# A change to a kernel

A Trainium2 kernel in raw Bass. Each change is traced through the code before it is run; then its result is given, and at the end why.

## The inputs

From the reference program:

~~~python
D_MODEL = 1024
BATCH = 1
SEQ = 128
DEPTH = 2
DEC_BATCH = 1
DEC_SEQ = 128
PAST_LEN = 128
GRID_W = 64
N_EVEN = (DEPTH + 1) // 2
N_ODD = DEPTH // 2
POOL_WINDOWS = (2, 4, 8, 16)
POOL_GROUPS = 4
POOL_GROUP_DIM = D_MODEL // 8
POOL_DIM = POOL_GROUPS * POOL_GROUP_DIM
HEAD_DIM = 64
N_Q_HEADS = (D_MODEL // 2) // HEAD_DIM
N_KV_HEADS = 2
Q_PER_KV = N_Q_HEADS // N_KV_HEADS
Q_DIM = N_Q_HEADS * HEAD_DIM
KV_DIM = N_KV_HEADS * HEAD_DIM
ATTN_WINDOW = 128
ATTN_BLOCK = 128
ATTN_SCALE = HEAD_DIM ** -0.5
ROPE_BASE = 10000.0
ROPE_AXIS_DIM = HEAD_DIM // 2
IN_AB = POOL_DIM + Q_DIM + 2 * KV_DIM
MIX_AB = POOL_DIM + Q_DIM
CONV_DIM = D_MODEL
CONV_WIDTH = 31
N_GROUPS = 4
EXPERTS_PER_GROUP = 4
N_EXPERTS = N_GROUPS * EXPERTS_PER_GROUP
TOP_K_IN_GROUP = 2
EXPERT_HIDDEN = D_MODEL // 2
EPS = 1e-6
NEG_BIG = -1e30
kernel_name = "hybrid_pool_swa_conformer_hmoe_dit_step"
~~~

The reference program's inputs, by name, type and shape:

~~~text
x_prompt: float32 [1, 128, 1024]
x_sample: float32 [1, 128, 1024]
cache_k: float32 [1, 1, 128, 2, 64]
cache_v: float32 [1, 1, 128, 2, 64]
c: float32 [1, 1024]
c_ctx: float32 [1024]
w_ada: float32 [2, 1024, 6144]
b_ada: float32 [2, 6144]
norm_mix_g: float32 [2, 1024]
norm_ffn_g: float32 [2, 1024]
w_in_ab: float32 [1, 1024, 1280]
pool_w: float32 [1, 4, 128, 128]
pool_scale: float32 [1, 512]
attn_sink: float32 [1, 8]
w_out_ab: float32 [1, 1024, 1024]
conv_w1: float32 [1, 1024, 2048]
conv_b1: float32 [1, 2048]
conv_dw: float32 [1, 31, 1024]
conv_dw_b: float32 [1, 1024]
conv_ln_g: float32 [1, 1024]
conv_ln_b: float32 [1, 1024]
conv_w2: float32 [1, 1024, 1024]
conv_b2: float32 [1, 1024]
router_grp: float32 [2, 1024, 4]
router_exp: float32 [2, 4, 1024, 4]
moe_w1: float32 [2, 16, 1024, 512]
moe_w3: float32 [2, 16, 1024, 512]
moe_w2: float32 [2, 16, 512, 1024]
final_g: float32 [1024]
~~~

## The kernel

This version passes the check below. Parts that the changes do not touch are left out, as marked.

~~~python
from contextlib import ExitStack
import numpy as np
import concourse.bass as bass
from concourse import mybir
P = 128
ALU = mybir.AluOpType
ACT = mybir.ActivationFunctionType
F32 = mybir.dt.float32
AX = mybir.AxisListType
D = 1024
DC = D // P
TG = 128
NT = 2 * TG
HD = 64
NH = 8
NE = 16
FF = 512
FC = FF // P
EPS = 1e-6
SCALE = HD ** -0.5
TAPS = 31
HALF = TAPS // 2
UL = TG + 2 * HALF
WINDOWS = (2, 4, 8, 16)
APAD = 8
AL = TG + 2 * APAD
PE_CHUNKS = (6, 7)
DVE_CHUNKS = ((0, 1, 2), (3, 4, 5))
UNROLL = 10
DIAGS = 16
BLOCK = 8
SLOTS = 6
PAIRS = NE // 2
CAP = 64
LIMITS = (CAP + 0.5, 2 * CAP + 0.5)
TW = 512
C_ID, C_ROT, C_COS, C_SIN, C_CNT, C_SEL, C_IOTA, C_UPPER = 0, 128, 256, 384, 512, 1024, 1036, 1164
C_W = 1292
V_NMIX, V_NFFN, V_FIN, V_CB1, V_DWB, V_LNG, V_LNB, V_CB2, V_PSC, V_CCTX, V_C = (
    0, 16, 32, 40, 56, 64, 72, 80, 88, 92, 100)
V_ROWS = 108
def ada_keys(l, *parts):
    return [("ada", l, 2 * p + h) for p in parts for h in range(2)]
ADA_SCALE_0, ADA_SHIFT_0 = ada_keys(0, 1), ada_keys(0, 0)
ADA_PROJ_0 = ada_keys(0, 2, 3)
ADA_SOFTMAX_0 = ada_keys(0, 4)
ADA_ROOT = (ada_keys(0, 5), ada_keys(1, 5))
ADA_ROUTE_0 = ada_keys(1, 0, 1)
ADA_CONV = ada_keys(1, 2, 3, 4)
ADA_GROUPS = (ADA_SCALE_0, ADA_SHIFT_0, ADA_PROJ_0, ADA_SOFTMAX_0, ADA_ROOT[0], ADA_ROUTE_0, ADA_CONV, ADA_ROOT[1])
ADA = {key: n for n, keys in enumerate(ADA_GROUPS) for key in keys}
ADA_MOST = max(len(keys) for keys in ADA_GROUPS)
def weight_stream():
    moe = lambda l: [(k, l, 2 * i + u) for i in range(PAIRS) for k in ("w1", "w3", "w2") for u in range(2)]
    return (ADA_SCALE_0 + ADA_SHIFT_0 + [("in", 0, n) for n in range(3)] + ADA_PROJ_0 + ADA_SOFTMAX_0
            + [("out", 0, n) for n in range(2)] + ADA_ROOT[0] + ADA_ROUTE_0 + moe(0)
            + [("cw1", 1, n) for n in (0, 2, 1, 3)] + ADA_CONV
            + [("cw2", 1, n) for n in range(2)] + ADA_ROOT[1] + moe(1))
STREAM = weight_stream()
TILE = {key: n for n, key in enumerate(STREAM)}
def backbone(nc, x_prompt, x_sample, cache_k, cache_v, c, c_ctx, w_ada, b_ada, norm_mix_g, norm_ffn_g,
# ... lines 62 to 64 left out
    with ExitStack() as ctx:
        def sb(name, shape, dt=F32):
            return ctx.enter_context(nc.sbuf_tensor(name, shape, dt))
        def sem(name):
            return ctx.enter_context(nc.semaphore(name))
        ps = ctx.enter_context(nc.psum_tensor("ps", [P, 8, 512], F32))
# ... lines 71 to 84 left out
        hT = sb("hT", [P, DC, NT])
        sq = sb("sq", [P, DC, NT])
        vec = sb("vec", [P, V_ROWS])
        bias = sb("bias", [P, 2, 48])
        dw = sb("dw", [P, DC, TAPS])
        wr = sb("wr", [P, 2, DC, 20])
        sinkrow = sb("sinkrow", [1, NH])
# ... lines 92 to 120 left out
        work = sb("work", [P, 6144])
        rows_v = work[0:V_ROWS, 0:P]
        rows_b = work[0:96, P:2 * P]
        rows_r = work[0:80, 2 * P:6 * P]
        rows_dw = work[0:TAPS, 6 * P:6 * P + D]
        probs = work[:, 0:3072].rearrange("p (n k) -> p n k", k=TG)
        probsT = work[:, 3072:6144].rearrange("p (n k) -> p n k", k=TG)
        upad = work[:, 0:DC * 2 * UL].rearrange("p (c g t) -> p c g t", c=DC, g=2)
        conv = work[:, 2560:2560 + DC * NT].rearrange("p (c t) -> p c t", c=DC)
        pick = work[:, 0:2 * P].rearrange("p (g j) -> p g j", g=2)
        pick_gate = work[:, 2 * P:4 * P].rearrange("p (g j) -> p g j", g=2)
# ... lines 132 to 188 left out
        y_done = [sem(f"y_done{n}") for n in range(4)]
        s_dve = sem("s_dve")
        s_act = sem("s_act")
        s_pool = sem("s_pool")
        qkv_done = sem("qkv_done")
        a_ready = sem("a_ready")
        qraw_ready = sem("qraw_ready")
        rot_done = sem("rot_done")
        qk_ready = sem("qk_ready")
        kv_ready = sem("kv_ready")
        scores_done = sem("scores_done")
        nmax_ready = sem("nmax_ready")
        exp_ready = sem("exp_ready")
        probs_ready = sem("probs_ready")
        pt_done = sem("pt_done")
        pt_ready = sem("pt_ready")
        pv_done = sem("pv_done")
        pooled_ready = sem("pooled_ready")
        pool_done = sem("pool_done")
        mix_ready = sem("mix_ready")
        glu_done = sem("glu_done")
        sig_ready = sem("sig_ready")
        u_ready = sem("u_ready")
        value_ready = sem("value_ready")
        gated_u_ready = sem("gated_u_ready")
        tap_done = sem("tap_done")
        conv_ready = sem("conv_ready")
        mean_done = sem("mean_done")
        mean_ready = sem("mean_ready")
        cent_ready = sem("cent_ready")
        csq_ready = sem("csq_ready")
        var_done = sem("var_done")
        croot_ready = sem("croot_ready")
        cn_ready = sem("cn_ready")
        cs_ready = sem("cs_ready")
        yb_ready = sem("yb_ready")
        route_done = sem("route_done")
        gexp_in = sem("gexp_in")
        gexp_out = sem("gexp_out")
        gate_ready = sem("gate_ready")
        mask_ready = sem("mask_ready")
        rank_done = sem("rank_done")
        htok_done = sem("htok_done")
        htok_ready = sem("htok_ready")
        pick_ready = [sem(f"pick_ready_round{r}") for r in range(2)]
        spread_done = [sem(f"spread_done_round{r}") for r in range(2)]
        spread_ready = [sem(f"spread_ready_round{r}") for r in range(2)]
        gather_done = [sem(f"gather_done_round{r}") for r in range(2)]
        hsel_lo = [sem(f"hsel_lo_round{r}") for r in range(2)]
# ... lines 238 to 259 left out
        def wtile(key):
            w = ring[:, TILE[key] % SLOTS, :]
            return w.rearrange("p (k n) -> p k n", k=FC if key[0] == "w2" else DC)
        def landed(eng, key):
            n = TILE[key]
            eng.wait_ge(slot_full[n % SLOTS], 16 * (n // SLOTS + 1))
        def used(eng, key):
            eng.wait_ge(tiles_used, TILE[key] + 1)
        def product(eng, done, kind, l, k):
            if k % 4 < 2:
                eng.wait_ge(done, k // 4 + 1)
            else:
                used(eng, (kind, l, k // 4))
        SOURCE = {
# ... lines 274 to 279 left out
        LAST_IN = ("in", 0, 2)
        block = ctx.enter_context(nc.Block())
        @block.sync
        def _(sp):
            def load(key):
                n = TILE[key]
                src = SOURCE[key[0]](key[1], key[2])
                width = src.shape[1]
                dst = ring[:, n % SLOTS, 0:DC * width].rearrange("p (k n) -> p k n", k=DC)
                if n >= SLOTS:
                    sp.wait_ge(tiles_used, n - SLOTS + 1)
                sp.dma_start(dst, src.rearrange("(k p) n -> p k n", p=P)).then_inc(slot_full[n % SLOTS], 16)
            for g, x in enumerate((x_prompt, x_sample)):
                sp.dma_start(xtok[:, g, :], x[0]).then_inc(s_x, 16)
            sp.wait_ge(small_issued, 2)
            for key in STREAM[:TILE["w1", 0, 0]]:
                load(key)
            def load_experts(l):
                first = TILE["w1", l, 0]
                with sp.Fori(0, PAIRS) as i:
                    for j, w in enumerate((moe_w1, moe_w3, moe_w2)):
                        for u in range(2):
                            n = first + 2 * j + u
                            k = FC if j == 2 else DC
                            dst = ring[:, n % SLOTS, :].rearrange("p (k n) -> p k n", k=k)
                            src = w[l, bass.ds(i * 2 + u, 1)].rearrange("o (k p) n -> p (o k) n", p=P)
                            sp.wait_ge(tiles_used, i * 6 + (n - SLOTS + 1))
                            sp.dma_start(dst, src).then_inc(slot_full[n % SLOTS], 16)
            load_experts(0)
            for key in STREAM[TILE["w2", 0, NE - 1] + 1:TILE["w1", 1, 0]]:
                load(key)
            load_experts(1)
            for g, y in enumerate((y_prompt, y_sample)):
                sp.wait_ge(out_ready[g], 2)
                sp.dma_start(y[0], xtok[:, g, :]).then_inc(s_out, 16)
            sp.wait_ge(s_out, 64)
        @block.tensor
        def _(pe):
            def mm(out, lhsT, rhs, start=True, stop=True):
                return nc.tensor.matmul(out, lhsT, rhs, start=start, stop=stop, skip_group_check=True)
            def ada_rows(keys, j):
                landed(pe, keys[j])
                w = wtile(keys[j])
                if j == 0 and ADA[keys[0]]:
                    pe.wait_ge(part_ready, ADA[keys[0]])
                at = 2 * (ADA_MOST - 1 - j)
                for k in range(DC):
                    q = 32 * (k % 4)
                    last = mm(ps_part[q:q + 32, :], csil[:, k, at:at + 32], w[:, k, :], j == 0 and k < 4, True)
                last.then_inc(tiles_used, 1)
            def ada_turn(keys):
                n, a, b = ADA[keys[0]], keys[0][2], keys[-1][2] + 1
                pe.wait_ge(part_ready, n + 1)
                for m in range(4):
                    last = mm(ps_ada4[:, m, a:b, :], part[:, n % 2, m * P:(m + 1) * P], sel[:, 0:2 * (b - a)])
                last.then_inc(mod_done, 1)
            def ada(keys):
                for j in range(len(keys)):
                    ada_rows(keys, j)
                ada_turn(keys)
            def column_sums(dst, src, ready, count, done):
                for k in range(DC):
                    pe.wait_ge(ready, count(k))
                    last = mm(dst, ones[:, :], src[:, k, :], k == 0, k == DC - 1)
                last.then_inc(done, 1)
            def norm_sum(n, k):
                pe.wait_ge(sq_ready[n], k + 1)
                last = mm(ps_norm, ones[:, :], sq[:, k, :], k == 0, k == DC - 1)
                if k == DC - 1:
                    last.then_inc(ss_done[n], 1)
            def norm_sums(n, start=0):
                for k in range(start, DC):
                    norm_sum(n, k)
# ... lines 353 to 379 left out
            def project(key, out, ready=None):
                landed(pe, key)
                w = wtile(key)
                for m in range(4):
                    for k in range(DC):
                        if ready is not None and m == 0:
                            pe.wait_ge(ready, k + 1)
                        last = mm(out(m), w[:, k, m * P:(m + 1) * P], hT[:, k, :], k == 0, k == DC - 1)
                last.then_inc(tiles_used, 1)
# ... lines 389 to 466 left out
            def moe(l, n):
# ... lines 468 to 498 left out
                with pe.Fori(0, PAIRS) as i:
                    n = i + l * PAIRS
                    def tile_landed(j):
                        pe.wait_ge(slot_full[tiles[j] % SLOTS], i * 16 + 16 * (tiles[j] // SLOTS + 1))
                    way = pe.value_load(path[0:1, bass.ds(i, 1)], min_val=0, max_val=2)
                    def compact(r, last_round):
                        pe.wait_ge(pick_ready[r], n + (l + 1 if r == 0 else 1))
                        for g in range(2):
                            last = nc.tensor.transpose(ps[:, 7, g * TG:(g + 1) * TG], pick_gate[:, g, :], ident)
# ... lines 508 to 514 left out
                        for w, bank, j in ((w1, 6, 0), (w3, 7, 2)):
                            tile_landed(j)
                            tile_landed(j + 1)
                            if j == 0:
                                pe.wait_ge(hsel_lo[r], n + 1)
                            else:
                                pe.wait_ge(spread_ready[r], n + 1)
                            for k in range(DC):
# ... lines 523 to 606 left out
            moe(0, 1)
            norm_sums(2)
            for h in range(2):
                for half, j in ((0, 0), (1, 2)):
                    key = ("cw1", 1, h + j)
                    landed(pe, key)
                    w = wtile(key)
                    for m in range(4):
                        b = (4 * h + m) % 6
                        if half == 0 and 4 * h + m >= 6:
                            pe.wait_ge(u_ready, 4 * h + m - 5)
                        for k in range(DC):
                            if h == 0 and half == 0 and m == 0:
                                pe.wait_ge(h_ready[2], k + 1)
                            last = mm(ps[:, b, half * NT:(half + 1) * NT], w[:, k, m * P:(m + 1) * P],
                                      hT[:, k, :], k == 0, k == DC - 1)
                        if half and m < 3:
                            last.then_inc(glu_done, 1)
                    last.then_inc(tiles_used, 1)
            pe.wait_ge(mod_taken, 6)
            for n in range(len(PE_CHUNKS) * (TAPS + 1)):
                j, t = divmod(n, TAPS + 1)
                k = PE_CHUNKS[j]
                if t == 0:
                    pe.wait_ge(gated_u_ready, j + 1)
                    pe.wait_ge(u_ready, 4)
                pe.wait_ge(diag_ready, n + 1)
                rows = upad[:, k, :, t:t + TG] if t < TAPS else ones[:, 0:1].unsqueeze(2).to_broadcast([P, 2, TG])
                last = mm(ps[:, 2 + j, 0:NT], diag[:, n % DIAGS, :], rows, t == 0, t == TAPS)
                last.then_inc(diag_used if t < TAPS else dconv_done, 1)
                b = n // BLOCK
                if n % BLOCK == BLOCK - 1 and b <= len(ADA_CONV):
                    if b < len(ADA_CONV):
                        ada_rows(ADA_CONV, b)
                    else:
                        ada_turn(ADA_CONV)
            pe.wait_ge(conv_ready, 1)
            pe.wait_ge(dconv_ready, len(PE_CHUNKS))
            column_sums(ps[:, 5, 0:NT], conv, conv_ready, lambda k: 1, mean_done)
            column_sums(ps[:, 4, 0:NT], sq, csq_ready, lambda k: k + 1, var_done)
            for n in range(2):
                key = ("cw2", 1, n)
                landed(pe, key)
                w = wtile(key)
                for m in range(4):
                    for k in range(DC):
                        if n == 0 and m == 0:
                            pe.wait_ge(cs_ready, k + 1)
                        last = mm(psx[:, 4 * n + m, :], w[:, k, m * P:(m + 1) * P], hT[:, k, :],
                                  k == 0, k == DC - 1)
                    if m == 1:
                        last.then_inc(y_done[2], 1)
                    if 4 * n + m == DC - 2:
                        for k in range(DC // 2):
                            norm_sum(3, k)
                last.then_inc(tiles_used, 1)
            norm_sums(3, DC // 2)
            moe(1, 3)
            norm_sums(4)
            pe.wait_ge(hpre_ready[4], DC)
            for g in range(2):
                for k in range(DC):
# ... lines 669 to 672 left out
        def _(act):
            def vrow(at, src):
                n = src.shape[0] // P
                act.dma_start(rows_v[at:at + n, :], src.rearrange("(r p) -> r p", p=P)).then_inc(s_rows, 16)
# ... lines 677 to 692 left out
            act.wait_ge(s_fill, 1)
            nc.scalar.activation(csil[:, :, 2 * ADA_MOST - 2:2 * ADA_MOST].rearrange("p k g -> p g k"), vec[:, V_CCTX:V_CCTX + 2 * DC].rearrange("p (g k) -> p g k", g=2),
                                 ACT.Silu).then_inc(s_csil, 1)
            def squares(n, start, stop):
                for k in range(start, stop):
                    act.wait_ge(x_ready[n], k + 1)
                    nc.scalar.activation(sq[:, k, :], xT[:, k, :], ACT.Square).then_inc(sq_ready[n], 1)
            def norm_act(n, shift, meanwhile=None, start=0):
                squares(n, start, DC)
                act.wait_ge(ss_done[n], 1)
                nc.scalar.activation(root[:, :], ps_norm, ACT.Sqrt, bias=eps[:, 0:1],
                                     scale=1.0 / D).then_inc(root_ready[n], 1)
                if meanwhile is not None:
                    meanwhile()
# ... lines 707 to 710 left out
                for k in range(DC):
                    act.wait_ge(hpre_ready[n], k + 1)
                    for g in range(2):
                        last = nc.scalar.activation(hT[:, k, g * TG:(g + 1) * TG], hT[:, k, g * TG:(g + 1) * TG],
                                                    ACT.Identity, bias=mod[:, shift[0], shift[1] + k, g:g + 1])
                    last.then_inc(h_ready[n], 1)
            def take_part(keys):
                n = ADA[keys[0]]
                used(act, keys[-1])
                if n >= 2:
                    act.wait_ge(mod_done, n - 1)
                nc.scalar.activation(part[:, n % 2, :], ps_part, ACT.Copy).then_inc(part_ready, 1)
            def take_first_parts():
                take_part(ADA_SCALE_0)
                take_part(ADA_SHIFT_0)
# ... lines 726 to 729 left out
            nc.scalar.activation(apad[:, :, :, APAD:APAD + TG],
                                 psx[:, 0:4, :].rearrange("p c (g t) -> p c g t", g=2), ACT.Copy).then_inc(a_ready, 1)
            act.wait_ge(qkv_done, 1)
            nc.scalar.activation(kvctx[:, :], ps[:, 5, 0:2 * P], ACT.Copy).then_inc(kv_ready, 1)
            act.wait_ge(kv_ready, 1)
            act.dma_start(state_k[0, 0].rearrange("t h d -> t (h d)"), kvctx[:, 0:P]).then_inc(s_out, 16)
# ... lines 736 to 738 left out
            for h in range(NH):
                nc.scalar.activation(probs[:, h, :], ps[:, h // 4, (h % 4) * P:(h % 4 + 1) * P], ACT.Exp,
                                     bias=nmax[:, 0, h:h + 1], scale=SCALE,
                                     accum_out=rsum[:, 0, h:h + 1]).then_inc(exp_ready, 1)
            for h in range(NH):
                nc.scalar.activation(probs[:, 8 + 2 * h:10 + 2 * h, :],
                                     ps[:, 2 + h // 2, (h % 2) * NT:(h % 2 + 1) * NT].rearrange(
                                         "p (s k) -> p s k", s=2), ACT.Exp,
                                     bias=nmax[:, 1, h:h + 1], scale=SCALE,
                                     accum_out=rsum[:, 1, h:h + 1]).then_inc(exp_ready, 1)
            act.wait_ge(nmax_ready, 2)
            nc.scalar.activation(esink[:, :, :], esink[:, :, :], ACT.Exp).then_inc(exp_ready, 1)
            take_part(ADA_SOFTMAX_0)
            for b in (1, 3, 5):
                act.wait_ge(pt_done, b + 1)
                nc.scalar.activation(probsT[:, 4 * b:4 * b + 4, :], ps[:, b, :], ACT.Copy).then_inc(pt_ready, 1)
            act.wait_ge(pv_done, 1)
            nc.scalar.activation(mixT[:, 4:8, :], psx[:, 0:4, :], ACT.Copy).then_inc(mix_ready, 1)
            norm_act(1, (0, 24), lambda: take_part(ADA_ROOT[0]))
            def moe_act(l):
                for b in range(4):
                    act.wait_ge(htok_done, 4 * l + b + 1)
                    nc.scalar.activation(htok[:, b // 2, (b % 2) * 512:(b % 2 + 1) * 512], ps[:, b, :],
                                         ACT.Copy).then_inc(htok_ready, 1)
                act.wait_ge(gexp_in, l + 1)
                nc.scalar.activation(rs[:, 2:4, :], rs[:, 0:2, :], ACT.Exp).then_inc(gexp_out, 1)
# ... lines 765 to 769 left out
                with act.Fori(0, PAIRS) as i:
                    n = i + l * PAIRS
                    way = act.value_load(path[0:1, bass.ds(i, 1)], min_val=0, max_val=2)
                    def compact(r, last_round):
                        act.wait_ge(gather_done[r], n * 2 + 1)
                        nc.scalar.activation(hsel[:, 0:4, :], ps[:, 4, :].rearrange("p (k j) -> p k j", k=4),
                                             ACT.Copy).then_inc(hsel_lo[r], 1)
                        act.wait_ge(hid_done[r], n * 2 + 1)
                        nc.scalar.activation(sil, ps[:, 6, :], ACT.Silu).then_inc(sil_ready[r], 1)
                        act.wait_ge(turn_done[r], n * 2 + 1)
                        nc.scalar.activation(hidT[:, 0:2, :], ps[:, 6, 0:2 * P].rearrange("p (f j) -> p f j", f=2),
                                             ACT.Copy).then_inc(hidT_lo[r], 1)
                        act.wait_ge(ysel_done[r], n * 2 + 1)
                        nc.scalar.activation(ysel[:, 0:512], ps[:, 4, :], ACT.Copy).then_inc(ysel_lo[r], 1)
                    with act.If(way == 0):
                        compact(0, True)
# ... lines 786 to 794 left out
                            act.sem_inc(dense_sil_ready, 2 * FC)
                        with act.Else():
                            for u in range(2):
                                for m in range(FC):
                                    act.wait_ge(dense_done, n * 2 * FC + (FC * u + m + 1))
                                    if u:
                                        act.wait_ge(dense_act_ready, n * 2 * FC + (m + 1))
                                    nc.scalar.activation(dense_sil[:, m, :], ps[:, 4 + m, 0:NT],
                                                         ACT.Silu).then_inc(dense_sil_ready, 1)
                            for r in range(2):
                                act.sem_inc(hsel_lo[r], 1)
                                act.sem_inc(sil_ready[r], 1)
                                act.sem_inc(hidT_lo[r], 1)
                                act.sem_inc(ysel_lo[r], 1)
            moe_act(0)
            norm_act(2, (1, 0))
            def sigmoids(a, b):
                for m in range(a, b):
                    if m % 4 == 3:
                        used(act, ("cw1", 1, 2 + m // 4))
                    else:
                        act.wait_ge(glu_done, 3 * (m // 4) + m % 4 + 1)
                    nc.scalar.activation(sq[:, m, :], ps[:, m % 6, NT:2 * NT], ACT.Sigmoid,
                                         bias=vec[:, V_CB1 + DC + m:V_CB1 + DC + m + 1]).then_inc(sig_ready, 1)
                    if m in PE_CHUNKS:
                        act.wait_ge(u_ready, 1)
                        nc.scalar.activation(upad[:, m, :, HALF:HALF + TG],
                                             ps[:, m % 6, 0:NT].rearrange("p (g t) -> p g t", g=2), ACT.Identity,
                                             bias=vec[:, V_CB1 + m:V_CB1 + m + 1]).then_inc(value_ready, 1)
            def diagonals(b):
                for n in range(b * BLOCK, (b + 1) * BLOCK):
                    j, t = divmod(n, TAPS + 1)
                    k = PE_CHUNKS[j]
                    if n >= DIAGS:
                        before = n - DIAGS
                        if before % (TAPS + 1) == TAPS:
                            act.wait_ge(dconv_done, before // (TAPS + 1) + 1)
                        else:
                            act.wait_ge(diag_used, before - before // (TAPS + 1) + 1)
                    tap = dw[:, k, t:t + 1] if t < TAPS else vec[:, V_DWB + k:V_DWB + k + 1]
                    nc.scalar.activation(diag[:, n % DIAGS, :], ident, ACT.Copy, scale=tap).then_inc(diag_ready, 1)
            blocks = len(PE_CHUNKS) * (TAPS + 1) // BLOCK
            sigmoids(0, 4)
            diagonals(0)
            diagonals(1)
            sigmoids(4, DC)
            for b in range(blocks):
                if b == len(ADA_CONV):
                    take_part(ADA_CONV)
                if b + 2 < blocks:
                    diagonals(b + 2)
            for j, k in enumerate(PE_CHUNKS):
                act.wait_ge(dconv_done, j + 1)
                nc.scalar.activation(conv[:, k, :], ps[:, 2 + j, 0:NT], ACT.Copy).then_inc(dconv_ready, 1)
            act.wait_ge(mean_done, 1)
            nc.scalar.activation(mean[:, :], ps[:, 5, 0:NT], ACT.Copy, scale=1.0 / D).then_inc(mean_ready, 1)
            for k in range(DC):
                act.wait_ge(cent_ready, k + 1)
                nc.scalar.activation(sq[:, k, :], conv[:, k, :], ACT.Square).then_inc(csq_ready, 1)
            act.wait_ge(var_done, 1)
            nc.scalar.activation(root[:, :], ps[:, 4, 0:NT], ACT.Sqrt, bias=eps[:, 0:1],
                                 scale=1.0 / D).then_inc(croot_ready, 1)
            for k in range(DC):
                act.wait_ge(cn_ready, k + 1)
                nc.scalar.activation(hT[:, k, :], conv[:, k, :], ACT.Silu, bias=vec[:, V_LNB + k:V_LNB + k + 1],
                                     scale=vec[:, V_LNG + k:V_LNG + k + 1]).then_inc(cs_ready, 1)
            for k in range(DC):
                if k == DC // 2 + 1:
                    squares(3, 0, DC // 2)
                product(act, y_done[2], "cw2", 1, k)
                nc.scalar.activation(sq[:, k, :], psx[:, k, :], ACT.Identity,
                                     bias=vec[:, V_CB2 + k:V_CB2 + k + 1]).then_inc(yb_ready, 1)
            norm_act(3, (1, 24), lambda: take_part(ADA_ROOT[1]), start=DC // 2)
            moe_act(1)
            norm_act(4, None)
            for g in range(2):
                act.wait_ge(out_t, g + 1)
                nc.scalar.activation(xtok[:, g, 0:512], ps[:, 2 * g, :], ACT.Copy).then_inc(out_ready[g], 1)
        @block.gpsimd
        def _(pool):
            def vrow(at, src):
                n = src.shape[0] // P
                pool.dma_start(rows_v[at:at + n, :], src.rearrange("(r p) -> r p", p=P)).then_inc(s_rows_conv, 16)
            vrow(V_CB1, conv_b1[0])
            vrow(V_DWB, conv_dw_b[0])
            vrow(V_LNG, conv_ln_g[0])
            vrow(V_LNB, conv_ln_b[0])
            vrow(V_CB2, conv_b2[0])
            vrow(V_PSC, pool_scale[0])
            pool.dma_start(rows_dw[:, :], conv_dw[0]).then_inc(s_rows_conv, 16)
            pool.dma_start(cktok[:, :], cache_k[0, 0].rearrange("t h d -> t (h d)")).then_inc(s_kv, 16)
            pool.dma_start(cvtok[:, :], cache_v[0, 0].rearrange("t h d -> t (h d)")).then_inc(s_kv, 16)
            pool.dma_start(poolw[:, :, :], pool_w[0].rearrange("g c d -> c g d")).then_inc(s_kv, 16)
            pool.sem_inc(small_issued, 1)
            nc.gpsimd.memset(csil[:, :, :], 0.0).then_inc(s_fill, 1)
            nc.gpsimd.memset(ones[:, :], 1.0)
            nc.gpsimd.memset(eps[:, :], EPS)
            nc.gpsimd.memset(gate[:, :, :], 0.0)
            nc.gpsimd.memset(slot[:, :, :], -1.0)
            nc.gpsimd.memset(zrow[:, :], 0.0).then_inc(s_fill, 1)
            nc.gpsimd.memset(apad[:, :, :, :], 0.0).then_inc(s_fill, 1)
            pool.wait_ge(a_ready, 1)
            src, at = apad, 0
            for n in range(4):
                step = 1 << n
                length = AL - 2 * step + 1
                dst = asum[:, n % 2]
                nc.gpsimd.tensor_tensor(dst[:, n:4, :, 0:length], src[:, n:4, :, 0:length],
                                        src[:, n:4, :, step:step + length], ALU.add).then_inc(s_pool, 1)
                pool.wait_ge(s_pool, 3 * n + 1)
                lo = APAD - WINDOWS[n] // 2
                nc.gpsimd.tensor_tensor(mean4[:, :, :], dst[:, n, :, lo:lo + TG],
                                        icnt[:, n:n + 1, :].to_broadcast([P, 2, TG]), ALU.mult).then_inc(s_pool, 1)
                pool.wait_ge(s_pool, 3 * n + 2)
                last = nc.gpsimd.tensor_tensor(apad[:, n, :, APAD:APAD + TG], mean4[:, :, :],
                                               apad[:, n, :, APAD:APAD + TG], ALU.subtract).then_inc(s_pool, 1)
                pool.wait_ge(s_pool, 3 * n + 3)
                src = dst
            pool.sem_inc(pooled_ready, 1)
            for j, k in enumerate(PE_CHUNKS):
                pool.wait_ge(value_ready, j + 1)
                rows = upad[:, k, :, HALF:HALF + TG]
                nc.gpsimd.tensor_tensor(rows, rows, sq[:, k, :].rearrange("p (g t) -> p g t", g=2),
                                        ALU.mult).then_inc(gated_u_ready, 1)
        @block.vector
        def _(dve):
            chain = [0]
            V = nc.vector
            def link(ins):
                chain[0] += 1
                ins.then_inc(s_dve, 1)
                dve.wait_ge(s_dve, chain[0])
            def take_mod(l, p0, p1):
                dve.wait_ge(mod_done, ADA["ada", l, 2 * p1 - 1] + 1)
                a, b = 8 * p0, 8 * p1
                link(V.tensor_tensor(mod[:, l, a:b, :], ps_ada[:, a:b, :],
                                     bias[:, l, a:b].unsqueeze(2).to_broadcast([P, b - a, 2]), ALU.add))
                for which, p, v in ((0, 1, V_NMIX), (1, 4, V_NFFN)):
                    if p0 <= p < p1:
                        g = vec[:, v + DC * l:v + DC * (l + 1)].unsqueeze(2).to_broadcast([P, DC, 2])
                        link(V.scalar_tensor_tensor(out=gain[:, l, which], in0=mod[:, l, 8 * p:8 * p + 8, :],
                                                    scalar=1.0, in1=g, op0=ALU.add, op1=ALU.mult))
                dve.sem_inc(mod_taken, 1)
            def norm_root(n):
                dve.wait_ge(root_ready[n], 1)
                link(V.reciprocal(rstd[:, :], root[:, :]))
            def norm_dve(n, g_of):
                norm_root(n)
                norm_rows(n, g_of)
            def norm_rows(n, g_of):
                for k in range(DC):
                    for g in range(2):
                        t = slice(g * TG, (g + 1) * TG)
                        last = V.scalar_tensor_tensor(out=hT[:, k, t], in0=xT[:, k, t], scalar=g_of(k, g),
                                                      in1=rstd[:, t], op0=ALU.mult, op1=ALU.mult)
                    last.then_inc(hpre_ready[n], 1)
            def residual(n, y, l, part, ready):
                for k in range(DC):
                    ready(k)
                    for g in range(2):
                        t = slice(g * TG, (g + 1) * TG)
                        last = V.scalar_tensor_tensor(out=xT[:, k, t], in0=y[:, k, t],
                                                      scalar=mod[:, l, 8 * part + k, g:g + 1],
                                                      in1=xT[:, k, t], op0=ALU.mult, op1=ALU.add)
                    last.then_inc(x_ready[n], 1)
            for k in range(DC):
                dve.wait_ge(s_xt, k // 2 + 1)
                V.tensor_copy(xT[:, k, :], psx[:, k, :]).then_inc(x_ready[0], 1)
            dve.wait_ge(s_vt, 1)
            V.tensor_copy(vec[:, :], ps[:, 4, 0:V_ROWS]).then_inc(s_vec, 1)
            V.tensor_copy(bias[:, :, :], ps[:, 4, 128:224].rearrange("p (l m) -> p l m", l=2))
            V.tensor_copy(dw[:, :, :], ps[:, 5, 0:DC * TAPS].rearrange("p (c t) -> p c t", c=DC))
            V.tensor_copy(sink[:, :], ps[:, 4, 256:256 + NH])
            pr = ps[:, 6, 0:320].rearrange("p (e r) -> p e r", e=4)
# ... lines 969 to 994 left out
            link(V.tensor_tensor(rt2[:, 4, :], ps[:, 4, 0:P], sin, ALU.mult))
            V.tensor_tensor(qT[:, :, TG:NT], rt[:, 0:4, :], rt2[:, 0:4, :], ALU.add).then_inc(qk_ready, 1)
            link(V.tensor_tensor(kT[:, 0, TG:NT], rt[:, 4, :], rt2[:, 4, :], ALU.add))
            V.tensor_copy(kT[0:64, 1, TG:NT], kT[64:128, 0, TG:NT])
            V.tensor_copy(kT[64:128, 1, TG:NT], kT[0:64, 0, TG:NT]).then_inc(qk_ready, 1)
# ... lines 1000 to 1008 left out
            V.tensor_tensor(esink[:, :, :], nmax[:, :, :], sink[:, :].unsqueeze(1).to_broadcast([P, 2, NH]),
                            ALU.add).then_inc(nmax_ready, 1)
            dve.wait_ge(exp_ready, 17)
            link(V.tensor_tensor(rden[:, :, :], rsum[:, :, :], esink[:, :, :], ALU.add))
            link(V.reciprocal(rden[:, :, :], rden[:, :, :]))
            for h in range(NH):
# ... lines 1015 to 1027 left out
            for m in range(4):
                last = V.tensor_scalar(mixT[:, m, :], psx[:, 4 + m, :], vec[:, V_PSC + m:V_PSC + m + 1], None,
                                       ALU.mult)
            last.then_inc(mix_ready, 1)
            residual(1, psx, 0, 2, lambda k: product(dve, y_done[0], "out", 0, k))
            norm_dve(1, lambda k, g: gain[:, 0, 1, k, g:g + 1])
            def first_match(out, eq, a, b):
                link(V.tensor_copy(a, eq))
                link(V.tensor_tensor(a[:, :, 1:4], eq[:, :, 1:4], eq[:, :, 0:3], ALU.add))
                link(V.tensor_copy(b, a))
                link(V.tensor_tensor(b[:, :, 2:4], a[:, :, 2:4], a[:, :, 0:2], ALU.add))
                link(V.scalar_tensor_tensor(out=out, in0=b, scalar=1.0, in1=eq, op0=ALU.is_equal, op1=ALU.mult))
            def wide(v, n=4):
                return v.unsqueeze(2).to_broadcast([P, 2, n])
            def route(l):
# ... lines 1043 to 1067 left out
                dve.wait_ge(gexp_out, 2 * l + 2)
                link(V.tensor_reduce(gsum, rg[:, 1], AX.X, ALU.add))
                link(V.tensor_tensor(t0, rs[:, 2], rs[:, 3], ALU.add))
                link(V.tensor_tensor(t0, t0, gsum, ALU.mult))
                link(V.reciprocal(t0, t0))
# ... lines 1073 to 1075 left out
                link(V.tensor_tensor(rg[:, 9], rg[:, 9], wide(rs[:, 10]), ALU.mult))
                link(V.tensor_tensor(rg[:, 10], rg[:, 7], rg[:, 9], ALU.add))
                link(V.tensor_tensor(gate[:, :, 0:NE].rearrange("p g (a e) -> p g a e", a=4), sel,
                                     rg[:, 10].unsqueeze(2).to_broadcast([P, 2, 4, 4]), ALU.mult))
                dve.wait_ge(rank_done, l + 1)
                link(V.scalar_tensor_tensor(out=slot[:, :, 0:NE], in0=ps_rank[:, 0:2, :], scalar=1.0,
                                            in1=mask[:, :, :], op0=ALU.add, op1=ALU.mult))
                V.tensor_scalar(slot[:, :, 0:NE], slot[:, :, 0:NE], -1.0, None, ALU.add)
                link(V.tensor_reduce(crowd[:, :], ps_rank[:, 2, :].rearrange("p (i u) -> p i u", u=2), AX.X, ALU.max))
                link(V.tensor_scalar(over[:, :], crowd[:, :], LIMITS[1], None, ALU.is_gt))
                V.scalar_tensor_tensor(out=path[:, :], in0=crowd[:, :], scalar=LIMITS[0], in1=over[:, :],
                                       op0=ALU.is_gt, op1=ALU.add).then_inc(gate_ready, 1)
                dve.wait_ge(gate_ready, l + 1)
            def choose(l, i, later, r):
                shape = [P, 2, 2, CAP]
                e = slice(0, 2) if i is None else bass.ds(i * 2 + 2 * later, 2)
                V.tensor_tensor(pick.rearrange("p g (u j) -> p g u j", u=2),
                                iota[:, r * CAP:(r + 1) * CAP].unsqueeze(1).unsqueeze(1).to_broadcast(shape),
                                slot[:, :, e].unsqueeze(3).to_broadcast(shape), ALU.is_equal).then_inc(picked[r], 1)
                base = l * (PAIRS + 1) + later if r == 0 else l * PAIRS
                dve.wait_ge(picked[r], base + 1 if i is None else i + (base + 1))
                V.tensor_tensor(pick_gate.rearrange("p g (u j) -> p g u j", u=2),
                                pick.rearrange("p g (u j) -> p g u j", u=2),
                                gate[:, :, e].unsqueeze(3).to_broadcast(shape), ALU.mult).then_inc(pick_ready[r], 1)
            def experts(l):
# ... lines 1101 to 1103 left out
                if l == 0:
                    take_mod(0, 5, 6)
                    take_mod(1, 0, 2)
                else:
                    take_mod(1, 5, 6)
                with dve.Fori(0, PAIRS) as i:
                    n = i + l * PAIRS
                    way = dve.value_load(path[0:1, bass.ds(i, 1)], min_val=0, max_val=2)
                    def compact(r, last_round):
# ... lines 1113 to 1125 left out
                        if last_round:
                            choose(l, i, 1, 0)
                        else:
                            choose(l, i, 0, 1)
                        dve.wait_ge(ysel_done[r], n * 2 + 2)
# ... lines 1131 to 1173 left out
                                if r:
                                    dve.sem_inc(picked[1], 1)
                                    dve.sem_inc(pick_ready[1], 1)
                                dve.sem_inc(spread_ready[r], 1)
                                dve.sem_inc(hsel_hi[r], 1)
                                dve.sem_inc(hid_ready[r], 2)
                                dve.sem_inc(hidT_hi[r], 1)
                                dve.sem_inc(ysel_hi[r], 1)
                dve.wait_ge(pair_done, (l + 1) * PAIRS)
            route(0)
            experts(0)
            residual(2, psx, 0, 5, lambda k: None)
            norm_dve(2, lambda k, g: gain[:, 1, 0, k, g:g + 1])
            link(V.memset(upad[:, :, :, :], 0.0))
            cv = [conv[:, k, :].rearrange("p (g t) -> p g t", g=2) for k in range(DC)]
            def glu(m):
                dve.wait_ge(sig_ready, m + 1)
                V.scalar_tensor_tensor(out=upad[:, m, :, HALF:HALF + TG],
                                       in0=ps[:, m % 6, 0:NT].rearrange("p (g t) -> p g t", g=2),
                                       scalar=vec[:, V_CB1 + m:V_CB1 + m + 1],
                                       in1=sq[:, m, :].rearrange("p (g t) -> p g t", g=2),
                                       op0=ALU.add, op1=ALU.mult).then_inc(u_ready, 1)
            def convolve(r):
                chunks = DVE_CHUNKS[r]
                base, n = TAPS * len(chunks) * r, len(chunks)
                dve.wait_ge(u_ready, chunks[-1] + 1)
                for k in chunks:
                    V.tensor_scalar(cv[k], upad[:, k, :, 0:TG], dw[:, k, 0:1], vec[:, V_DWB + k:V_DWB + k + 1],
                                    ALU.mult, ALU.add).then_inc(tap_done, 1)
                with dve.Fori(0, (TAPS - 1) // UNROLL) as i:
                    for s in range(UNROLL):
                        tap = i * UNROLL + (s + 1)
                        for j, k in enumerate(chunks):
                            dve.wait_ge(tap_done, i * (UNROLL * n) + (base + s * n + j + 1))
                            V.scalar_tensor_tensor(out=cv[k], in0=upad[:, k, :, bass.ds(tap, TG)],
                                                   scalar=dw[:, k, bass.ds(tap, 1)], in1=cv[k],
                                                   op0=ALU.mult, op1=ALU.add).then_inc(tap_done, 1)
                dve.wait_ge(tap_done, base + TAPS * n)
            for m in range(4):
                glu(m)
            convolve(0)
            for m in range(4, PE_CHUNKS[0]):
                glu(m)
            convolve(1)
            dve.sem_inc(conv_ready, 1)
            take_mod(1, 2, 5)
            dve.wait_ge(mean_ready, 1)
            for k in range(DC):
                V.tensor_tensor(conv[:, k, :], conv[:, k, :], mean[:, :], ALU.subtract).then_inc(cent_ready, 1)
            dve.wait_ge(croot_ready, 1)
            link(V.reciprocal(rstd[:, :], root[:, :]))
            for k in range(DC):
                V.tensor_tensor(conv[:, k, :], conv[:, k, :], rstd[:, :], ALU.mult).then_inc(cn_ready, 1)
            residual(3, sq, 1, 2, lambda k: dve.wait_ge(yb_ready, k + 1))
            norm_dve(3, lambda k, g: gain[:, 1, 1, k, g:g + 1])
            route(1)
            experts(1)
            residual(4, psx, 1, 5, lambda k: None)
            norm_dve(4, lambda k, g: vec[:, V_FIN + k:V_FIN + k + 1])
            for g in range(2):
                dve.wait_ge(out_t, g + 1)
                V.tensor_copy(xtok[:, g, 512:1024], ps[:, 2 * g + 1, :]).then_inc(out_ready[g], 1)
def shape_constants():
    t = np.zeros((P, C_W), np.float32)
    t[:, C_ID:C_ID + P] = np.eye(P, dtype=np.float32)
    axis, half = HD // 2, HD // 4
    for d in range(P):
        j = d % axis
        if j < half:
            t[d + half, C_ROT + d] = -1.0
        else:
            t[d - half, C_ROT + d] = 1.0
    inv = (10000.0 ** (-np.arange(0, axis, 2, dtype=np.float32) / axis)).astype(np.float32)
# ... lines 1247 to 1256 left out
    t[:, C_UPPER:C_UPPER + P] = np.triu(np.ones((P, P), np.float32), 1)
    for w, size in enumerate(WINDOWS):
        lo, hi = size // 2, size - size // 2 - 1
        count = np.clip(tok + hi + 1, 0, TG) - np.clip(tok - lo, 0, TG)
        t[:, C_CNT + w * P:C_CNT + (w + 1) * P] = (1.0 / count).astype(np.float32)
    return t
INPUTS = ("x_prompt", "x_sample", "cache_k", "cache_v", "c", "c_ctx", "w_ada", "b_ada", "norm_mix_g",
# ... lines 1264 to 1266 left out
OUTPUTS = (("y_prompt", (1, TG, D)), ("y_sample", (1, TG, D)), ("state_k", (1, 1, TG, 2, HD)),
           ("state_v", (1, 1, TG, 2, HD)))
def kernel(**inputs):
# ... lines 1270 to 1273 left out
    for name in INPUTS:
        a = np.ascontiguousarray(inputs[name])
        arrays[f"in_{name}"] = a
        args.append(nc.dram_tensor(f"in_{name}", a.shape, mybir.dt.from_np(a.dtype), kind="ExternalInput").ap())
    arrays["in_shape_consts"] = shape_constants()
    args.append(nc.dram_tensor("in_shape_consts", (P, C_W), F32, kind="ExternalInput").ap())
    for name, shape in OUTPUTS:
        args.append(nc.dram_tensor(f"out_{name}", shape, F32, kind="ExternalOutput").ap())
# ... lines 1282 to 1285 left out
~~~

## The check

Each version is built for the chip and then run in the instruction-level simulator with its race detector on. The run must end, and the outputs must be finite and agree with the reference within bounds. A version can fail by a data race, a semaphore race, a deadlock, NaN or inf, wrong values, a read of memory that it has not written, or a refusal by the build. The simulator fills memory that was never written with NaN and refuses most reads of bytes that still belong to an earlier tile.

## Change 1, to the kernel above

~~~diff
--- before.py
+++ after.py
@@ -25,7 +25,8 @@
 APAD = 8
 AL = TG + 2 * APAD
 PE_CHUNKS = (6, 7)
-DVE_CHUNKS = ((0, 1, 2), (3, 4, 5))
+AP_CHUNK = 5
+DVE_CHUNKS = ((0, 1, 2), (3, 4))
 UNROLL = 10
 DIAGS = 16
 BLOCK = 8
@@ -210,6 +211,8 @@
         sig_ready = sem("sig_ready")
         u_ready = sem("u_ready")
         value_ready = sem("value_ready")
+        product_ready = sem("product_ready")
+        sum_done = sem("sum_done")
         gated_u_ready = sem("gated_u_ready")
         tap_done = sem("tap_done")
         conv_ready = sem("conv_ready")
@@ -628,7 +631,7 @@
                 j, t = divmod(n, TAPS + 1)
                 k = PE_CHUNKS[j]
                 if t == 0:
-                    pe.wait_ge(gated_u_ready, j + 1)
+                    pe.wait_ge(gated_u_ready, j + 2)
                     pe.wait_ge(u_ready, 4)
                 pe.wait_ge(diag_ready, n + 1)
                 rows = upad[:, k, :, t:t + TG] if t < TAPS else ones[:, 0:1].unsqueeze(2).to_broadcast([P, 2, TG])
@@ -641,6 +644,7 @@
                     else:
                         ada_turn(ADA_CONV)
             pe.wait_ge(conv_ready, 1)
+            pe.wait_ge(sum_done, TAPS - 1)
             pe.wait_ge(dconv_ready, len(PE_CHUNKS))
             column_sums(ps[:, 5, 0:NT], conv, conv_ready, lambda k: 1, mean_done)
             column_sums(ps[:, 4, 0:NT], sq, csq_ready, lambda k: k + 1, var_done)
@@ -816,7 +820,7 @@
                         act.wait_ge(glu_done, 3 * (m // 4) + m % 4 + 1)
                     nc.scalar.activation(sq[:, m, :], ps[:, m % 6, NT:2 * NT], ACT.Sigmoid,
                                          bias=vec[:, V_CB1 + DC + m:V_CB1 + DC + m + 1]).then_inc(sig_ready, 1)
-                    if m in PE_CHUNKS:
+                    if m >= AP_CHUNK:
                         act.wait_ge(u_ready, 1)
                         nc.scalar.activation(upad[:, m, :, HALF:HALF + TG],
                                              ps[:, m % 6, 0:NT].rearrange("p (g t) -> p g t", g=2), ACT.Identity,
@@ -833,6 +837,21 @@
                             act.wait_ge(diag_used, before - before // (TAPS + 1) + 1)
                     tap = dw[:, k, t:t + 1] if t < TAPS else vec[:, V_DWB + k:V_DWB + k + 1]
                     nc.scalar.activation(diag[:, n % DIAGS, :], ident, ACT.Copy, scale=tap).then_inc(diag_ready, 1)
+            def products(start, stop):
+                k = AP_CHUNK
+                for t in range(start, min(stop, TAPS)):
+                    rows = upad[:, k, :, t:t + TG]
+                    if t == 0:
+                        act.wait_ge(gated_u_ready, 1)
+                        act.wait_ge(u_ready, 4)
+                        nc.scalar.activation(cv5, rows, ACT.Identity, scale=dw[:, k, 0:1],
+                                             bias=vec[:, V_DWB + k:V_DWB + k + 1]).then_inc(product_ready, 1)
+                    else:
+                        if t > 4:
+                            act.wait_ge(sum_done, t - 4)
+                        nc.scalar.activation(sq[:, t % 4, :].rearrange("p (g t) -> p g t", g=2), rows, ACT.Copy,
+                                             scale=dw[:, k, t:t + 1]).then_inc(product_ready, 1)
+            cv5 = conv[:, AP_CHUNK, :].rearrange("p (g t) -> p g t", g=2)
             blocks = len(PE_CHUNKS) * (TAPS + 1) // BLOCK
             sigmoids(0, 4)
             diagonals(0)
@@ -843,6 +862,7 @@
                     take_part(ADA_CONV)
                 if b + 2 < blocks:
                     diagonals(b + 2)
+                    products(6 * b, 6 * b + 6)
             for j, k in enumerate(PE_CHUNKS):
                 act.wait_ge(dconv_done, j + 1)
                 nc.scalar.activation(conv[:, k, :], ps[:, 2 + j, 0:NT], ACT.Copy).then_inc(dconv_ready, 1)
@@ -911,11 +931,17 @@
                 pool.wait_ge(s_pool, 3 * n + 3)
                 src = dst
             pool.sem_inc(pooled_ready, 1)
-            for j, k in enumerate(PE_CHUNKS):
+            for j, k in enumerate((AP_CHUNK,) + PE_CHUNKS):
                 pool.wait_ge(value_ready, j + 1)
                 rows = upad[:, k, :, HALF:HALF + TG]
                 nc.gpsimd.tensor_tensor(rows, rows, sq[:, k, :].rearrange("p (g t) -> p g t", g=2),
                                         ALU.mult).then_inc(gated_u_ready, 1)
+            total = conv[:, AP_CHUNK, :]
+            for t in range(1, TAPS):
+                pool.wait_ge(product_ready, t + 1)
+                if t > 1:
+                    pool.wait_ge(sum_done, t - 1)
+                nc.gpsimd.tensor_tensor(total, total, sq[:, t % 4, :], ALU.add).then_inc(sum_done, 1)
         @block.vector
         def _(dve):
             chain = [0]
@@ -1195,7 +1221,7 @@
                                        op0=ALU.add, op1=ALU.mult).then_inc(u_ready, 1)
             def convolve(r):
                 chunks = DVE_CHUNKS[r]
-                base, n = TAPS * len(chunks) * r, len(chunks)
+                base, n = TAPS * sum(len(c) for c in DVE_CHUNKS[:r]), len(chunks)
                 dve.wait_ge(u_ready, chunks[-1] + 1)
                 for k in chunks:
                     V.tensor_scalar(cv[k], upad[:, k, :, 0:TG], dw[:, k, 0:1], vec[:, V_DWB + k:V_DWB + k + 1],
@@ -1212,7 +1238,7 @@
             for m in range(4):
                 glu(m)
             convolve(0)
-            for m in range(4, PE_CHUNKS[0]):
+            for m in range(4, AP_CHUNK):
                 glu(m)
             convolve(1)
             dve.sem_inc(conv_ready, 1)
~~~

### Trace

1. Hunks in order.
 - Constants: `AP_CHUNK = 5`; `DVE_CHUNKS` becomes (0,1,2),(3,4).
 - Semaphores `product_ready` and `sum_done` are added.
 - PE: the wait on `gated_u_ready` moves from j+1 to j+2, and a wait on `sum_done` 30 comes before the column sums.
 - ACT: the value write to `upad` now covers m = 5, 6, 7. `products` writes `conv[:, 5, :]` and `sq` rows 0..3, and is called after each `diagonals(b + 2)`.
 - Pool: gates chunks 5, 6, 7, then adds 30 products into `conv[:, 5, :]`.
 - DVE: `base` is computed from a sum of lengths, and `glu` runs for m = 0..4 only.

2. Coverage of taps. `blocks` = 2·32/8 = 8, so `b + 2 < blocks` holds for b = 0..5. `products(6 * b, 6 * b + 6)` gives t = 0..5, 6..11, and so on, and at b = 5 the range 30..36 is cut by `min(stop, TAPS)` to t = 30. That is 31 products. Pool adds `range(1, TAPS)`, 30 sums, so `sum_done` ends at 30, which is exactly what PE waits for. `cv5` is assigned after the `def` but before the first call, so the name resolves.

3. Chunk 5's value path. Is bank 5 complete when ACT reads it? For m = 5 the sigmoid waits `glu_done` 3·1+1+1 = 5. PE increments it on half 1 of m = 0,1,2 (h = 0), then m = 4,5, so the fifth is chunk 5, and its half 0 was issued earlier on PE, whose matmuls complete in program order. ACT then writes `upad[:, 5, :, HALF:...]` after `act.wait_ge(u_ready, 1)`; the DVE memset of `upad` is followed by a `link` wait before glu(0), so the zero padding has landed. DVE no longer touches bank 5. PE meanwhile writes banks 0 and 1 for chunks 6 and 7, guarded by `u_ready` 1 and 2. There is no bank conflict.

4. Gating on Pool. `value_ready` rises 1, 2, 3 for chunks 5, 6, 7, and the tuple `(AP_CHUNK,) + PE_CHUNKS` takes them in that order. For chunk 5 it reads `sq[:, 5, :]`, written by the sigmoid just before the value activation; the Trainium skill's ScalarE queue is strict FIFO, and the increment sits on the later activation. Both operands are fp32 in SBUF, 2×128 wide, legal for Pool. `gated_u_ready` becomes 1, 2, 3, so PE for chunk 6 (j = 0) waits 2 and for chunk 7 waits 3. Both match.

5. Count of `u_ready`. It now ends at 5 instead of 6. Does any wait ask for 6? PE asks 1, 2 and 4; ACT asks 1 and 4; `convolve(0)` asks 3, and `convolve(1)` asks `chunks[-1] + 1` = 5. None of these exceeds five.

6. Product 0. ACT waits `gated_u_ready` 1 and `u_ready` 4, then writes `cv5` as scale·rows + bias. Scale and bias are [P,1] SBUF operands, which the activation accepts. Where does `conv` chunk 5 lie? work columns 2560+1280 = 3840 to 4096, while `upad` ends at 8·2·158 = 2528, so they are disjoint. Could an expert buffer in `work` still be in use? Gating follows `value_ready`, which follows `u_ready` 1, which DVE raises only after `dve.wait_ge(pair_done, ...)`, residual 2 and norm 2. The internals of the expert bodies are left out, but that wait precedes the new write.

7. Rows of `sq` as a ring. Are sigmoids 0..3 still needed when products overwrite them? Their readers are glu(0..3), finished at `u_ready` 4. DVE glu(4) may still run, but reads row 4, and Pool's gating reads rows 5..7. Products t = 1,2,3,4 go to rows 1,2,3,0. Product 5 reuses row 1 after `sum_done` 1, the sum of t = 1. Product 17 reuses row 1 after `sum_done` 13. Product 30 reuses row 2 after `sum_done` 26, the sum of t = 26, which read row 2. Each wait names the exact last reader.

8. Pool sums. For t = 1 it waits `product_ready` 2, covering product 0 in `total` and product 1 in row 1. For t = 2 it waits 3 and `sum_done` 1; for t = 30 it waits 31 and 29. The running read-modify-write has a completion wait between neighbours, so the Trainium skill's warning that consecutive Pool instructions are no barrier is met, and partitions match anyway. The first sum follows the gating of chunk 7 but touches other bytes. Only ACT raises `product_ready` and only Pool raises `sum_done`, so no mixed increments can meet a wait.

9. Can the queues lock? ACT at b = 0 issues diagonals 16..23, waiting `diag_used` 1..8. PE supplies those once `gated_u_ready` is 2 and diagonals 0..7 exist; Pool gives the 2 after sigmoids(4, 8), already issued on ACT. Then product 5 waits sum 1, which needs only products 0 and 1. Through b = 5 ACT depends on Pool by at most sum 26, which needs `product_ready` 27, issued earlier. PE's turn of `ADA_CONV` at n = 55 needs `take_part` at b = 6, reached after product 30; PE tap work before it (to n = 55) needs only diagonals through block 6, issued at b = 4. PE's wait on `sum_done` comes after all its taps, and Pool's sums wait on PE only through ACT's queue. This order has no cycle.

10. DVE convolution. For r = 0, base 0 and n = 3, ending at 93. For r = 1, base = 31·3 = 93 and n = 2. The openers raise it to 95. i = 0, s = 0, j = 0 waits 94, the opener of chunk 3; j = 1 waits 95. i = 1, s = 0, j = 0 waits 20+94 = 114, which is chunk 3's tap 10 (93 + 10·2 + 1). The last, i = 2, s = 9, j = 1, waits 40+93+18+2 = 153; the final wait is 93+62 = 155, reached by 5·31 increments. The bases agree.

11. After the sums. PE reads `conv` after `conv_ready` (chunks 0..4), `sum_done` 30 (chunk 5) and `dconv_ready` 2 (chunks 6, 7). DVE's subtract in `conv[:, 5, :]` follows `mean_ready`, itself after `mean_done`, so after Pool. ACT's squares overwrite `sq` rows 0..3 only after `cent_ready`, behind the same chain. Banks 4 and 5: DVE's read of bank 4 precedes `conv_ready`, ACT's reads precede `dconv_ready`. Later reuse of `work` by `choose` is on DVE, behind that chain too.

12. Values. Chunk 5 receives bias + tap 0 and then taps 1..30 in order, each `dw[:, 5, t]` times the gated row shifted by t; this is the same sum as DVE formed, in fp32. Two semaphores are added; part of the list is left out.

13. Weighing: every count closes. The riskiest new access is the product write into `sq[:, t % 4, :]`, closed by `act.wait_ge(u_ready, 4)` at t = 0 and `act.wait_ge(sum_done, t - 4)` after; next is PE's read of chunk 5, closed by `pe.wait_ge(sum_done, TAPS - 1)`. The forecast is a pass.

Verdict before the run: it passes the check (chance of passing: 92 in 100).

### Result

The version passed the check.

## Why change 1 passed

A near version failed with a data race:

~~~text
RaceCondition: Single-core race (core 0)
READ(work) without proper synchronization with prior op WRITE(work) which is DVE instruction #371, but this READ is only synchronized with DVE instructions through #370.
[cut]
~~~

From that version to this one:

~~~diff
--- before.py
+++ after.py
@@ -1222,5 +1222,5 @@
             def convolve(r):
                 chunks = DVE_CHUNKS[r]
-                base, n = TAPS * len(chunks) * r, len(chunks)
+                base, n = TAPS * sum(len(c) for c in DVE_CHUNKS[:r]), len(chunks)
                 dve.wait_ge(u_ready, chunks[-1] + 1)
                 for k in chunks:
~~~

The change could most easily have broken in DVE's own counter. `DVE_CHUNKS` is now uneven, so `tap_done` stands at 31·3 = 93 when `convolve(1)` starts with n = 2. The line `base, n = TAPS * sum(len(c) for c in DVE_CHUNKS[:r]), len(chunks)` gives base 93. The first taps then wait for 94 and 95, the openers of chunks 3 and 4, and the last wait is 155 = 5·31.

The near version kept `TAPS * len(chunks) * r`, which is 31·2·1 = 62. Its first tap waits for 63, already met, and its final wait is 124, 31 short of 155. The tap thus reads `cv[k]` in `work` with nothing confirming the write before it. That is the message's READ of `work`, ordered only through #370 and not #371. #371 is likely chunk 3's opener and #370 likely `glu(4)`, which `dve.wait_ge(u_ready, chunks[-1] + 1)` covers; the message names neither.

With the old (0,1,2),(3,4,5), the old formula gave 93 as well. The rule is in the message and in the Trainium skill's VectorE page: issue order on DVE does not make a same-engine read-after-write safe. The near version's effect on a chip was not run.

The trace in hindsight. The forecast was right. Step 10 decided it: it recounts base 93, waits 94, 95, 114 and 153, and the final 155, the values the near version misses. Steps 7 and 8 close the other real risk, the four-row ring in `sq` and Pool's running sum in `conv`; the simulator pass agrees with both. Step 4 rests on ScalarE's strict FIFO for the sigmoid's write of `sq`. Step 6 rests partly on left-out expert bodies, though it uses the printed `pair_done` wait. The pass settles step 9's deadlock doubt in the simulator only.

To carry over. When groups that share one running semaphore become uneven in size, recompute each group's base as the sum of all earlier increments, and check that the first and last waits name the exact write they protect, even on one engine.
